# One decoder layer: windowed attention, RWKV mixing, gates and gated feed-forward

A Trainium2 kernel in Tile, and a series of changes to it. Each change is traced through the code, then its result is given.

The kernel runs 512 prompt positions and 8 sample positions, 520 columns in all, through one layer. Each projection other than those by `w_lora` loads a weight tile with `wload` into `raw`, splits it into `hi` and `lo` from a pool of two slots per tag, and multiplies it in two halves of 260 columns in `gemm_chunk`, which sums three products per k-tile in one PSUM bank. Attention and the RWKV part write their intermediate results to DRAM tiles such as `OTD`, `TD` and `TE` and read them back; the feed-forward part at the end reads `w_down` in three loads per output row. The tensor engine multiplies, the vector and scalar engines split, evacuate and normalise, and the gpsimd, sync and scalar queues issue the transfers. Waits between engines and queues come from the tracked reads and writes of each tile, a slot is reused only after all accesses to its old tile, and `Pinned` keeps matmuls and transposes in the order of the code.

## The inputs

The reference program's inputs, by name, type and shape:

~~~text
x_prompt: float32 [1, 512, 1024]
x_sample: float32 [8, 1, 1024]
cache_kv_g1: float32 [1, 8, 128, 2, 8, 64]
cache_kv_g2: float32 [1, 8, 512, 2, 8, 64]
cache_kv_g3: float32 [1, 8, 2048, 2, 8, 64]
state_shift: float32 [1, 8, 3360]
state_wkv: float32 [1, 8, 16, 64, 64]
norm_mix: float32 [1, 1024]
w_in: float32 [1, 1024, 10016]
mu_shift: float32 [1, 3360]
w0: float32 [1, 1024]
w2: float32 [1, 64, 1024]
a0: float32 [1, 1024]
a2: float32 [1, 64, 1024]
g2: float32 [1, 160, 1024]
k_k: float32 [1, 1024]
k_a: float32 [1, 1024]
r_k: float32 [1, 16, 64]
gn_w: float32 [1, 1024]
gn_b: float32 [1, 1024]
w_proj_a: float32 [1, 512, 1024]
w_proj_b: float32 [1, 1024, 1024]
w_out: float32 [1, 1024, 1024]
norm_ffn: float32 [1, 1024]
w_gate: float32 [1, 1024, 2816]
w_up: float32 [1, 1024, 2816]
w_down: float32 [1, 2816, 1024]
norm_final: float32 [1024]
~~~

## The kernel

This version passes the check below. Parts that the changes do not touch are left out, as marked.

~~~python
from contextlib import ExitStack
import numpy as np
import concourse.bass as bass
import concourse.tile as tile
from concourse import mybir
FP = mybir.dt.float32
FR = mybir.dt.float32r
I32 = mybir.dt.int32
AF = mybir.ActivationFunctionType
ALU = mybir.AluOpType
PSUM = bass.MemoryType.PSUM
DRAM = bass.MemoryType.DRAM
T = 512
NS = 8
NT = T + NS
CH = NT // 2
D = 1024
KD = D // 128
DFF = 2816
KF = DFF // 128
HB = 16
NP = HB // 2
HA = 8
C = 64
NC = T // C
TB = NT // 5
GROUPS = ((128, 1), (512, 4), (2048, 16))
PAST = 4096
RMS_EPS = 1e-6
GN_EPS = 64e-5
KAPPA = 0.5 * float(np.exp(-0.5))
NEG = -1.0e30
SHIFT0 = 4608
WAHEAD = 400
LATER = 4000
GATE0 = 7968
SLACK = 6
RATE = 1.0
PIN = True
def _tile_cols():
    cols = [np.arange(SHIFT0 + 3072, SHIFT0 + 3200), np.arange(SHIFT0 + 3200, SHIFT0 + 3328)]
    for g in range(3):
        for kind in range(3):
            for n in range(4):
                s = g * 1536 + kind * 512 + n * 128
                cols.append(np.arange(s, s + 128))
    for p in range(NP):
        for kind in range(3):
            s = SHIFT0 + kind * 1024 + p * 128
            cols.append(np.arange(s, s + 128))
    for n in range(16):
        s = GATE0 + n * 128
        cols.append(np.arange(s, s + 128))
    return np.stack(cols)
W_LORA, W_XG, W_ATT, W_RKV, W_GATE = 0, 1, 2, 38, 62
def _kt(w, n_out=128):
    k, n = w.shape
    return np.ascontiguousarray(
        w.reshape(k // 128, 128, n // n_out, n_out).transpose(2, 1, 0, 3)
    )
def _feat(v):
    return np.ascontiguousarray(v.reshape(-1, 128).T)
def _constants():
    c = {}
    c["ident"] = np.eye(128, dtype=np.float32)
    p = np.arange(128)
    c["bones"] = (p[:, None] // 64 == p[None, :] // 64).astype(np.float32)
    c["bsel"] = (p[:, None] // 64 == np.arange(2)[None, :]).astype(np.float32)
    s = (p % 64)[:, None]
# ... lines 70 to 155 left out
_OUTS = {
# ... lines 157 to 162 left out
def _assemble(r):
# ... lines 164 to 166 left out
    for g, (win, dil) in enumerate(GROUPS):
        o = r["o_kv"][g].reshape(2, HA, 64, NT)
        pr = o[..., :T]
        if g:
            pr = pr.copy()
            pr[0] = o[0, :, :, :T].reshape(HA, 64, 4, 128).transpose(0, 1, 3, 2).reshape(HA, 64, T)
        keep = min(win, T)
        kvp.append(np.ascontiguousarray(pr[..., T - keep:].transpose(3, 0, 1, 2)).reshape(1, 1, keep, 2, HA, 64))
        kvs.append(np.ascontiguousarray(o[..., T:].transpose(3, 0, 1, 2)).reshape(1, NS, 1, 2, HA, 64))
    sh = r["o_shift"]
    full = np.empty((9, 3360), np.float32)
    tiles = [np.arange(3072, 3200), np.arange(3200, 3328)]
    for p in range(NP):
        for kind in range(3):
            tiles.append(np.arange(kind * 1024 + p * 128, kind * 1024 + p * 128 + 128))
    for n, c in enumerate(tiles):
        full[:, c] = sh[:, n].T
# ... lines 184 to 190 left out
    return tuple(np.ascontiguousarray(o) for o in out)
def _bc(ap, shape):
    return ap.to_broadcast(shape)
def program(tc, I, O, dbg=None):
    nc = tc.nc
    V, S, G, E, SY = nc.vector, nc.scalar, nc.gpsimd, nc.tensor, nc.sync
    XQ = G
    class Pinned:
        def matmul(self, *a, **k):
            return tc.keep_in_program_order(nc.tensor.matmul(*a, **k))
        def transpose(self, *a, **k):
            return tc.keep_in_program_order(nc.tensor.transpose(*a, **k))
    if PIN:
        E = Pinned()
    ctx = ExitStack()
    uid = [0]
    def nm(s):
        uid[0] += 1
        return f"{s}_{uid[0]}"
    cp = ctx.enter_context(tc.tile_pool(name="const", bufs=1))
    wp = ctx.enter_context(tc.tile_pool(name="w", bufs=2))
    mmp = ctx.enter_context(tc.tile_pool(name="mm", bufs=4, space=PSUM))
    axp = ctx.enter_context(tc.tile_pool(name="ax", bufs=2, space=PSUM))
    chp = ctx.enter_context(tc.tile_pool(name="ch", bufs=2, space=PSUM))
    drp = ctx.enter_context(tc.tile_pool(name="dr", bufs=1, space=DRAM))
    def const(name, shape, src=None):
        t = cp.tile(shape, FP, name=name)
        G.dma_start(out=t[:], in_=I[src or name])
        return t
    def bank(pool=None, tag="ax"):
        return axp.tile([128, 512], FP, name=nm("ax"), tag="ax")
    def wload(ap, nk, cols=128):
        raw = wp.tile([128, KD, 128], FP, name=nm("raw"), tag="raw")
        hi = wp.tile([128, KD, 128], FR, name=nm("whi"), tag="whi")
        lo = wp.tile([128, KD, 128], FR, name=nm("wlo"), tag="wlo")
        pr = tc.cur_priority
        tc.cur_priority = max(0, pr - WAHEAD)
        SY.dma_start(out=raw[:, :nk, :cols], in_=ap)
        S.copy(out=hi[:, :nk, :cols], in_=raw[:, :nk, :cols])
        V.tensor_tensor(out=lo[:, :nk, :cols], in0=raw[:, :nk, :cols],
                        in1=hi[:, :nk, :cols].bitcast(FP), op=ALU.subtract)
        tc.cur_priority = pr
        return hi, lo
    def gemm_chunk(parts, c, cols=128, ps=None, stop=True):
        new = ps is None
        if new:
            ps = mmp.tile([128, 512], FP, name=nm("mm"), tag="mm")
        sl = slice(c * CH, c * CH + CH)
        n = len(parts)
        for i, (hi, lo, xh, xl, kw, kx) in enumerate(parts):
            a = hi[:, kw, :cols]
            xa = xh[kx][:, sl] if isinstance(xh, list) else xh[:, kx, sl]
            xb = xl[kx][:, sl] if isinstance(xl, list) else xl[:, kx, sl]
            E.matmul(ps[:cols, :CH], lhsT=a, rhs=xa, start=(new and i == 0), stop=False)
            E.matmul(ps[:cols, :CH], lhsT=a, rhs=xb, start=False, stop=False)
            E.matmul(ps[:cols, :CH], lhsT=lo[:, kw, :cols], rhs=xa, start=False, stop=(stop and i == n - 1))
        return ps
    def gemm_g(ap, nk, xh, xl, cols=128):
        hi, lo = wload(ap, nk, cols)
        parts = [(hi, lo, xh, xl, k, k) for k in range(nk)]
        out = []
        for c in range(2):
            out.append(gemm_chunk(parts, c, cols))
            yield
        return out
    def run(g):
        try:
            while True:
                next(g)
        except StopIteration as e:
            return e.value
    def gemm(*a):
        return run(gemm_g(*a))
    def woven(main, sides):
        acc = [0.0] * len(sides)
        alive = [True] * len(sides)
        def step(j):
            try:
                next(sides[j][0])
            except StopIteration:
                alive[j] = False
        i = 0
        for _ in main:
# ... lines 274 to 284 left out
    def rsqrt(pool, x, shape, pre):
        y = pool.tile(shape, FP, name=nm("rsy"), tag=pre + "rsy")
        t = pool.tile(shape, FP, name=nm("rst"), tag=pre + "rst")
        V.tensor_scalar(out=y[:].bitcast(I32), in0=x.bitcast(I32), scalar1=-0.5,
                        scalar2=1597463007.0, op0=ALU.mult, op1=ALU.add)
        for _ in range(3):
            V.tensor_tensor(out=t[:], in0=y[:], in1=y[:], op=ALU.mult)
            V.tensor_tensor(out=t[:], in0=t[:], in1=x, op=ALU.mult)
            V.tensor_scalar(out=t[:], in0=t[:], scalar1=-0.5, scalar2=1.5, op0=ALU.mult, op1=ALU.add)
            V.tensor_tensor(out=y[:], in0=y[:], in1=t[:], op=ALU.mult)
        return y
# ... lines 296 to 304 left out
    ones = cp.tile([128, 1], FP, name="ones")
    V.memset(ones[:], 1.0)
    omu = cp.tile([128, 27], FP, name="omu")
    V.tensor_scalar(out=omu[:], in0=mu[:], scalar1=-1.0, scalar2=1.0, op0=ALU.mult, op1=ALU.add)
    half = cp.tile([128, 4, 8], FP, name="half")
# ... lines 310 to 312 left out
    shout = cp.tile([128, 27, 9], FP, name="shout")
    V.memset(shout[:, 26], 0.0)
    def norm_stats(pool, acc, pre):
        st = bank()
        for b in range(5):
            E.matmul(st[:TB, b:b + 1], lhsT=acc[:, b * TB:(b + 1) * TB], rhs=ones[:], start=True, stop=True)
        v = pool.tile([TB, 5], FP, name=nm("nv"), tag=pre + "nv")
        V.tensor_scalar(out=v[:], in0=st[:TB, :5], scalar1=1.0 / D, scalar2=RMS_EPS, op0=ALU.mult, op1=ALU.add)
        r = rsqrt(pool, v[:], [TB, 5], pre)
        out = []
        for b0, b1 in ((0, 3), (3, 5)):
            pb = bank()
            for b in range(b0, b1):
                E.matmul(pb[:, (b - b0) * TB:(b - b0 + 1) * TB], lhsT=_bc(r[:, b:b + 1], [TB, 128]),
                         rhs=ident[:TB, :TB], start=True, stop=True)
            out.append((b0 * TB, b1 * TB, pb))
        return out
    def sumsq(pool, acc, x, k, pre):
        if k == 0:
            S.activation(out=acc, in_=x, func=AF.Square)
        else:
            q = pool.tile([128, NT], FP, name=nm("sq"), tag=pre + "sq")
            S.activation(out=q[:], in_=x, func=AF.Square)
            V.tensor_tensor(out=acc, in0=acc, in1=q[:], op=ALU.add)
    def split(pool, hi, lo, src, tag=None):
        S.copy(out=hi, in_=src)
        V.tensor_tensor(out=lo, in0=src, in1=hi.bitcast(FP), op=ALU.subtract)
    hctx = ExitStack()
    hp_ = hctx.enter_context(tc.tile_pool(name="h", bufs=1))
    hh = hp_.tile([128, KD, NT], FR, name="hh")
    hl = hp_.tile([128, KD, NT], FR, name="hl")
    with tc.tile_pool(name="n0", bufs=1, reuse_waits="tile") as n0, tc.tile_pool(name="n0b", bufs=2) as n0b:
        xt = n0.tile([128, KD, NT], FP, name="xt")
        for k in range(KD):
            SY.dma_start(out=xt[:, k], in_=I["xT"][:, k])
        acc = n0.tile([128, NT], FP, name="acc0")
# ... lines 349 to 351 left out
        for k in range(KD):
            t = n0b.tile([128, NT], FP, name=nm("hn"), tag="hn")
# ... lines 354 to 357 left out
    def win(n):
        return gemm(I["w_in"][n], KD, hh, hl)
    def win_g(n):
        return gemm_g(I["w_in"][n], KD, hh, hl)
    def evac(out, ps, rows=128):
        for c in range(2):
            S.copy(out=out[:rows, c * CH:(c + 1) * CH], in_=ps[c][:rows, :CH])
    gp_ = hctx.enter_context(tc.tile_pool(name="gate", bufs=2, reuse_waits="tile"))
    ep = hctx.enter_context(tc.tile_pool(name="early", bufs=1, reuse_waits="tile"))
    OAD = drp.tile([128, 4, NT], FP, name="OAD")
    OTD = drp.tile([128, 4, 3, T], FP, name="OTD")
    GTD = drp.tile([128, NP, NT], FP, name="GTD")
    BVD = drp.tile([128, NP, T], FP, name="BVD")
    OBD = drp.tile([128, NP, NT], FP, name="OBD")
    TAD = drp.tile([128, KD, NT], FP, name="TAD")
    GBD = drp.tile([128, KD, NT], FP, name="GBD")
    sp = hctx.enter_context(tc.tile_pool(name="sat", bufs=1, reuse_waits="tile"))
    def full(tag, bufs=1, dt=FP):
        return ep.tile([128, NT], dt, name=nm(tag), tag=tag, bufs=bufs)
    sg = ep.tile([128, 6, NP, NS], FP, name="sg")
    bvs = ep.tile([128, NP, NS], FP, name="bvs")
    gts = ep.tile([128, NP, NS], FP, name="gts")
    def attention():
        st = ExitStack()
        ap = st.enter_context(tc.tile_pool(name="att", bufs=1, reuse_waits="tile"))
        ap2 = st.enter_context(tc.tile_pool(name="att2", bufs=2, reuse_waits="tile"))
        rope = ap.tile([128, 2, NT], FP, name="rope")
        G.dma_start(out=rope[:], in_=I["rope"])
        amask = ap.tile([128, 512], FP, name="amask")
        G.dma_start(out=amask[:], in_=I["amask"])
        stat = sp.tile([128, 3, 2, 4, HA], FP, name="stat")
        late = []
        for g in range(3):
            dil = GROUPS[g][1]
            w0 = W_ATT + g * 12
            Q, K = [], []
            sga = sp.tile([128, 3, 4, NS], FP, name=nm("sga"), tag="sga", bufs=2)
            VT = ap2.tile([128, 4, HA, 64], FP, name=nm("VT"), tag="VT", bufs=2)
            for kind in range(3):
                for n in range(4):
                    ps = win(w0 + kind * 4 + n)
                    raw = ap2.tile([128, NT], FP, name=nm("raw"), tag="raw")
                    evac(raw, ps)
                    if kind < 2:
                        sw = ap2.tile([128, NT], FP, name=nm("sw"), tag="sw")
# ... lines 403 to 407 left out
                        qk = ap2.tile([128, NT], FP, name=nm("qk"), tag=f"qk{kind}", bufs=5)
                        if g == 0:
                            V.tensor_tensor(out=qk[:], in0=raw[:], in1=sw[:], op=ALU.add)
                        else:
                            def cl(t):
                                return t[:, :T].rearrange("p (l r) -> p r l", r=4)
                            V.tensor_tensor(out=qk[:, :T].rearrange("p (r l) -> p r l", r=4),
                                            in0=cl(raw), in1=cl(sw), op=ALU.add)
                            V.tensor_tensor(out=qk[:, T:], in0=raw[:, T:], in1=sw[:, T:], op=ALU.add)
                        (Q, K)[kind].append(qk)
                        src = qk
                        if kind == 1:
                            lo = T - 128 if g == 0 else 0
                            G.dma_start(out=O["o_kv"][g, 0, n, :, lo:], in_=qk[:, lo:])
                    else:
                        src = raw
                        lo = T - 128 if g == 0 else 0
                        G.dma_start(out=O["o_kv"][g, 1, n, :, lo:], in_=raw[:, lo:])
                        pt = bank()
                        for b in range(4):
                            cols = raw[:, b * 128:b * 128 + 128] if g == 0 else raw[:, b:T:4]
                            E.transpose(pt[:, b * 128:(b + 1) * 128], cols, ident[:])
                        S.copy(out=VT[:, :, 2 * n:2 * n + 2].rearrange("p b h d -> p b (h d)"),
                               in_=pt[:].rearrange("p (b x) -> p b x", b=4))
                    V.tensor_copy(out=sga[:, kind, n], in_=src[:, T:])
            for hp in range(4):
                nb = 7 if g == 0 else 4
                PT = ap2.tile([128, 2, 7, 128], FP, name=nm("PT"), tag="PT", bufs=1)
                for h2 in range(2):
                    h = 2 * hp + h2
                    r0 = h2 * 64
                    q, k = Q[hp][r0:r0 + 64], K[hp][r0:r0 + 64]
                    kw = 256 if g == 0 else 128
                    sm = ap2.tile([128, 4, kw], FP, name=nm("sm"), tag="sm", bufs=2)
                    nmx = ap2.tile([128, 4], FP, name=nm("nmx"), tag="nmx", bufs=4)
                    per = 512 // kw
                    for b0 in range(0, 4, per):
                        ps = bank()
                        for b in range(b0, b0 + per):
                            o = (b - b0) * kw
                            qb = q[:, b * 128:b * 128 + 128]
                            if g:
                                E.matmul(ps[:, o:o + 128], lhsT=qb, rhs=k[:, b * 128:b * 128 + 128], start=True, stop=True)
                                lo, m0 = 0, 256 if g == 1 else 384
                            elif b:
                                E.matmul(ps[:, o:o + 256], lhsT=qb, rhs=k[:, (b - 1) * 128:(b + 1) * 128], start=True, stop=True)
                                lo, m0 = 0, 0
                            else:
                                E.matmul(ps[:, o + 128:o + 256], lhsT=qb, rhs=k[:, 0:128], start=True, stop=True)
                                lo, m0 = 128, 128
                            V.tensor_tensor_reduce(out=sm[:, b, lo:], in0=ps[:, o + lo:o + kw],
                                                   in1=amask[:, m0:m0 + kw - lo], scale=1.0, scalar=-3.0e38,
                                                   op0=ALU.add, op1=ALU.max, accum_out=stat[:, g, 0, b, h:h + 1])
                    V.tensor_scalar_mul(out=nmx[:], in0=stat[:, g, 0, :, h], scalar1=-0.125)
                    for b in range(4):
                        lo = 128 if (g == 0 and b == 0) else 0
                        S.activation(out=sm[:, b, lo:], in_=sm[:, b, lo:], func=AF.Exp, scale=0.125,
                                     bias=nmx[:, b:b + 1], accum_out=stat[:, g, 1, b, h:h + 1])
                    blks = ([(0, 128)] + [(b, o) for b in range(1, 4) for o in (0, 128)]) if g == 0 else \
                        [(b, 0) for b in range(4)]
                    for i0 in range(0, nb, 4):
# ... lines 469 to 473 left out
                        V.tensor_copy(out=PT[:, h2, i0:i0 + m].rearrange("p a b -> p (a b)"), in_=ps[:, :m * 128])
                po = bank()
                for b in range(4):
                    for h2 in range(2):
                        h = 2 * hp + h2
                        o = po[h2 * 64:h2 * 64 + 64, b * 128:(b + 1) * 128]
                        if g == 0 and b:
                            E.matmul(o, lhsT=VT[:, b - 1, h], rhs=PT[:, h2, 2 * b - 1], start=True, stop=False)
                            E.matmul(o, lhsT=VT[:, b, h], rhs=PT[:, h2, 2 * b], start=False, stop=True)
                        else:
                            E.matmul(o, lhsT=VT[:, b, h], rhs=PT[:, h2, b], start=True, stop=True)
                ot = ap2.tile([128, T], FP, name=nm("ot"), tag="ot")
                if g == 0:
                    S.copy(out=ot[:], in_=po[:])
                else:
                    S.copy(out=ot[:].rearrange("p (l r) -> p r l", r=4),
                           in_=po[:].rearrange("p (r l) -> p r l", r=4))
                XQ.dma_start(out=OTD[:, hp, g], in_=ot[:])
            late.append(sample_group(g, sga))
            if g < 2:
                run(late.pop())
        st.close()
        return late, stat
    so = sp.tile([128, 3, 66], FP, name="so")
    first = sp.tile([128, 1], FP, name="first")
    G.dma_start(out=first[:], in_=I["first"])
    def sample_group(g, sga):
        ps = bank()
        for v in range(3):
            E.transpose(ps[:32, v * 128:(v + 1) * 128], sga[:, v].rearrange("p a b -> p (a b)"), ident[:])
        pv = ps[:32, :384].rearrange("p (v x) -> p v x", v=3)
        sv = sp.tile([128, 3, 64], FP, name=nm("sv"), tag="sv")
        for qd in range(4):
            h2 = qd % 2
            S.copy(out=sv[qd * 32:qd * 32 + 32], in_=pv[:, :, h2 * 64:h2 * 64 + 64])
        sc = sp.tile([128, 65], FP, name=nm("sc"), tag="sc")
        KR = 8
        for c in range(0, 64, KR):
            kt = sp.tile([128, KR, 64], FP, name=nm("kt"), tag="kt", bufs=2)
            G.dma_start(out=kt[:], in_=I["kcache"][g, :, c:c + KR])
            V.tensor_tensor(out=kt[:], in0=kt[:], in1=_bc(sv[:, 0].unsqueeze(1), [128, KR, 64]), op=ALU.mult)
            V.tensor_reduce(out=sc[:, c:c + KR], in_=kt[:], op=ALU.add, axis=mybir.AxisListType.X)
            yield
        t = sp.tile([128, 64], FP, name=nm("st"), tag="st")
        V.tensor_tensor(out=t[:], in0=sv[:, 1], in1=sv[:, 0], op=ALU.mult)
        V.tensor_reduce(out=sc[:, 64:65], in_=t[:], op=ALU.add, axis=mybir.AxisListType.X)
        V.tensor_reduce(out=so[:, g, 64:65], in_=sc[:], op=ALU.max, axis=mybir.AxisListType.X)
        nmx = sp.tile([128, 1], FP, name=nm("snm"), tag="snm")
        V.tensor_scalar_mul(out=nmx[:], in0=so[:, g, 64:65], scalar1=-0.125)
        S.activation(out=sc[:], in_=sc[:], func=AF.Exp, scale=0.125, bias=nmx[:])
        V.tensor_scalar(out=sc[:, 64:65], in0=sc[:, 64:65], scalar1=first[:], scalar2=None, op0=ALU.mult)
        V.tensor_reduce(out=so[:, g, 65:66], in_=sc[:], op=ALU.add, axis=mybir.AxisListType.X)
        for c in range(0, 64, KR):
            vt = sp.tile([128, KR, 64], FP, name=nm("vt"), tag="kt", bufs=2)
            G.dma_start(out=vt[:], in_=I["vcache"][g, :, c:c + KR])
            V.tensor_tensor(out=vt[:], in0=vt[:], in1=_bc(sc[:, 0:64].unsqueeze(1), [128, KR, 64]), op=ALU.mult)
            V.tensor_reduce(out=so[:, g, c:c + KR], in_=vt[:], op=ALU.add, axis=mybir.AxisListType.X)
            yield
        V.scalar_tensor_tensor(out=so[:, g, 0:64], in0=sv[:, 2], scalar=sc[:, 64:65], in1=so[:, g, 0:64],
                               op0=ALU.mult, op1=ALU.add)
    def sample_merge():
        yield
        e = sp.tile([128, 4], FP, name="sme")
# ... lines 537 to 545 left out
        s1 = sp.tile([64, 66], FP, name="s1")
        V.tensor_copy(out=s1[:], in_=so[64:128, 0])
        mx = sp.tile([64, 4], FP, name="smx")
# ... lines 549 to 553 left out
        os_ = sp.tile([64, 66], FP, name="os")
# ... lines 555 to 560 left out
        oas = sp.tile([128, 32], FP, name="oas")
# ... lines 562 to 565 left out
    def gate_tile(n):
        ps = yield from win_g(W_GATE + n)
        t = gp_.tile([128, NT], FP, name=nm("gt"), tag="g")
        for c in range(2):
            S.activation(out=t[:, c * CH:(c + 1) * CH], in_=ps[c][:, :CH], func=AF.Tanh, scale=0.5)
        return t
    def gate_b(n):
        t = yield from gate_tile(8 + n)
        G.dma_start(out=GBD[:, n], in_=t[:])
# ... lines 575 to 588 left out
    def rwkv(late, stat):
        st = ExitStack()
        rp = st.enter_context(tc.tile_pool(name="rw", bufs=1, reuse_waits="tile"))
        r2 = st.enter_context(tc.tile_pool(name="rw2", bufs=2, reuse_waits="tile"))
        Ex = rp.tile([128, NC, C + 1], FP, name="E")
        V.memset(Ex[:, :, 0:1], 1.0)
        QI = []
        for i in range(1):
            q = rp.tile([128, NC, 64], FP, name=f"QI{i}")
# ... lines 598 to 612 left out
        LW = ep.tile([128, NT], FR, name="LW")
        LA = ep.tile([128, NT], FR, name="LA")
        XGh = full("kkn", 1, FR)
        XGl = full("r", 1, FR)
        XS = full("v", 1, FR)
# ... lines 618 to 639 left out
        def lora_w(p):
            raw = ep.tile([128, 2, 128], FP, name=nm("lwr"), tag="lwr", bufs=2)
            SY.dma_start(out=raw[:], in_=I["w_lora"][p, :, 0:2])
            hi = ep.tile([128, 2, 128], FR, name=nm("lwh"), tag="lwh", bufs=1)
            lo = ep.tile([128, 2, 128], FR, name=nm("lwl"), tag="lwl", bufs=1)
            split(r2, hi[:], lo[:], raw[:])
            return hi, lo
        def gate_w(p):
            raw = ep.tile([128, 2, 128], FP, name=nm("lwr"), tag="lwr", bufs=2)
            SY.dma_start(out=raw[:], in_=I["w_lora"][p, :, 2:4])
            hi = ep.tile([128, 2, 128], FR, name=nm("lwh"), tag="lwh", bufs=1)
            lo = ep.tile([128, 2, 128], FR, name=nm("lwl"), tag="lwl", bufs=1)
            st3 = ep.tile([96, 128], FR, name=nm("lws"), tag="lws", bufs=1)
            split(r2, hi[:], lo[:], raw[:])
            S.copy(out=st3[:64], in_=raw[:64, 1])
            S.copy(out=st3[64:96], in_=lo[64:96, 1].bitcast(FP))
            return hi, lo, st3
        def small(prods):
            out = []
            for c in range(2):
                ps = bank()
                sl = slice(c * CH, (c + 1) * CH)
                for i, (w, xx) in enumerate(prods):
                    E.matmul(ps[:, :CH], lhsT=w, rhs=xx[:w.shape[0], sl], start=(i == 0), stop=(i == len(prods) - 1))
                out.append(ps)
            return out
        def prompt(ap):
            return ap[:, :T].rearrange("p (c t) -> p c t", c=NC)
        for p in range(NP):
            hi, lo, st3 = gate_w(p)
            pg = small([(hi[:, 0], XGh), (hi[:, 0], XGl), (lo[:, 0], XGh), (st3[:], XS)])
            t = gp_.tile([128, NT], FP, name=nm("gtt"), tag="g")
# ... lines 672 to 675 left out
        def pair(p):
# ... lines 677 to 695 left out
            PC = r2.tile([128, NC], FP, name=nm("PC"), tag="PC", bufs=4)
# ... lines 697 to 705 left out
            sv = r2.tile([TB, 10], FP, name=nm("kks"), tag="kks")
# ... lines 707 to 725 left out
            AR = r2.tile([128, NC, 2, C], FP, name=nm("AR"), tag="AR", bufs=4)
            BK = r2.tile([128, NC, 2, C], FP, name=nm("BK"), tag="BK", bufs=1)
# ... lines 728 to 732 left out
            GB = r2.tile([128, NC, 2 * C], FP, name=nm("GB"), tag="GB", bufs=4)
            GK = r2.tile([128, NC, 2 * C], FP, name=nm("GK"), tag="GK", bufs=4)
# ... lines 735 to 747 left out
            BT = r2.tile([128, NC, C], FP, name=nm("BT"), tag="BT", bufs=4)
            KT = r2.tile([128, NC, C], FP, name=nm("KT"), tag="KT", bufs=4)
# ... lines 750 to 760 left out
            VT = r2.tile([128, NC, C], FP, name=nm("VTr"), tag="VTr", bufs=4)
# ... lines 762 to 772 left out
            for c in range(2):
                sl = slice(c * CH, (c + 1) * CH)
                ps = bank()
                E.matmul(ps[:, :CH], lhsT=bones[:], rhs=rk[:, sl], start=True, stop=True)
                V.tensor_tensor(out=bv[:, sl], in0=v[:, sl], in1=ps[:, :CH], op=ALU.mult)
            V.tensor_scalar(out=bv[:], in0=bv[:], scalar1=feat[:, F_GNB, p:p + 1], scalar2=None, op0=ALU.add)
            for i, src in ((0, r), (2, k), (3, v), (4, kkn), (5, ta)):
                V.tensor_copy(out=sg[:, i, p], in_=src[:, T:])
            V.tensor_copy(out=bvs[:, p], in_=bv[:, T:])
            XQ.dma_start(out=BVD[:, p], in_=bv[:, :T])
            XQ.dma_start(out=O["o_shift"][:, n:n + 3], in_=shout[:, n:n + 3])
            st_.update(p=p, AR=AR, GB=GB, GK=GK, BT=BT, KT=KT, VT=VT, PC=PC)
            return st_
        def solve(ps2):
            TD = drp.tile([2, 4, NC, 32, 32], FP, name=nm("TD"))
            TE = drp.tile([2, 4, NC, 32, 32], FP, name=nm("TE"))
            for pl, s_ in enumerate(ps2):
                for q in range(4):
                    b = q % 2
                    XQ.dma_start(out=TD[pl, q].rearrange("c s t -> s c t"),
                                 in_=s_["GB"][q * 32:q * 32 + 32, :, b * 32:b * 32 + 32])
            LT = r2.tile([128, 32, 32], FP, name=nm("LT"), tag="LT", bufs=1)
            for a in range(2):
                XQ.dma_start(out=LT[a * 64:a * 64 + 64], in_=TD[:].rearrange("a q c s t -> (a q c) s t"))
            X = r2.tile([128, 16, 32], FP, name=nm("X"), tag="X", bufs=1)
            G.dma_start(out=X[:], in_=I["tinit"])
            for s in range(31):
                m = s // 2 + 1
                w = 31 - s
                t = r2.tile([128, 144], FP, name=nm("xt"), tag="xt", bufs=1)
                tv = t[:, :m * w].rearrange("p (m w) -> p m w", m=m)
                V.tensor_tensor(out=tv, in0=_bc(X[:, :m, s:s + 1], [128, m, w]),
                                in1=_bc(LT[:, s:s + 1, s + 1:], [128, m, w]), op=ALU.mult)
                V.tensor_tensor(out=X[:, :m, s + 1:], in0=X[:, :m, s + 1:], in1=tv, op=ALU.add)
                if s % 8 == 7:
                    yield
            te = TE[:].rearrange("a q c (j b) t -> (a q c) j b t", b=2)
            for a in range(2):
                XQ.dma_start(out=te[:, :, a], in_=X[a * 64:a * 64 + 64])
            for pl, s_ in enumerate(ps2):
                GB = s_["GB"]
                for q in range(4):
                    b = q % 2
                    XQ.dma_start(out=GB[q * 32:q * 32 + 32, :, b * 32:b * 32 + 32],
                                 in_=TE[pl, q].rearrange("c j t -> j c t"))
            for _ in range(SLACK):
                yield
            for pl, s_ in enumerate(ps2):
                GB = s_["GB"]
                T1 = r2.tile([128, NC, 32], FP, name=nm("T1"), tag="T1", bufs=1)
                V.transpose(out=T1[:], in_=GB[:, :, 0:32])
                ps = bank()
                for c in range(NC):
                    for h in range(2):
                        r0 = h * 64
                        E.matmul(ps[r0:r0 + 64, c * 32:c * 32 + 32], lhsT=GB[r0:r0 + 32, c, 0:64], rhs=T1[r0:r0 + 32, c],
                                 start=True, stop=True)
                yield
                qi = QI[0]
                V.tensor_copy(out=qi[:, :, 0:32], in_=ps[:, :256].rearrange("p (c x) -> p c x", c=NC))
                ps = bank()
                for c in range(NC):
                    for h in range(2):
                        r0 = h * 64
                        E.matmul(ps[r0:r0 + 64, c * 32:c * 32 + 32], lhsT=qi[r0 + 32:r0 + 64, c],
                                 rhs=GB[r0 + 32:r0 + 64, c, 32:64], start=True, stop=True)
                V.tensor_copy(out=GB[:, :, 32:64], in_=ps[:, :256].rearrange("p (c x) -> p c x", c=NC))
                yield
        def chain(ps2):
            Sp = [None, None]
            Y = [r2.tile([128, NC, C], FP, name=nm("Y"), tag="Y", bufs=2) for _ in ps2]
            W_, U_, Y_, S_ = (slice(j * 64, j * 64 + 64) for j in range(4))
            H = [slice(0, 64), slice(64, 128)]
            for c in range(NC):
                P, U = [], []
                for i, s_ in enumerate(ps2):
                    ps = chp.tile([128, 512], FP, name=nm("ch"), tag="ch")
# ... lines 850 to 855 left out
                    w = r2.tile([128, C], FP, name=nm("W"), tag="W", bufs=2)
# ... lines 857 to 859 left out
                for i, s_ in enumerate(ps2):
# ... lines 861 to 863 left out
                    u = r2.tile([128, C], FP, name=nm("U"), tag="U", bufs=2)
# ... lines 865 to 867 left out
                for i, s_ in enumerate(ps2):
# ... lines 869 to 873 left out
                    sn = r2.tile([128, C], FP, name=nm("S"), tag="S", bufs=4)
# ... lines 875 to 889 left out
            for i, s_ in enumerate(ps2):
# ... lines 891 to 893 left out
                mn = r2.tile([128, NC], FP, name=nm("gm"), tag="gm")
# ... lines 895 to 897 left out
                q = r2.tile([128, NC, C], FP, name=nm("gq"), tag="yf", bufs=1)
                S.activation(out=q[:], in_=y[:], func=AF.Square)
                vr = r2.tile([128, NC], FP, name=nm("gv"), tag="gv")
# ... lines 901 to 909 left out
                bvr = r2.tile([128, T], FP, name=nm("bvr"), tag="yf", bufs=1)
                XQ.dma_start(out=bvr[:], in_=BVD[:, p])
                yf = r2.tile([128, T], FP, name=nm("yf"), tag="Y", bufs=2)
# ... lines 913 to 918 left out
                br = r2.tile([128, T], FP, name=nm("br"), tag="yf", bufs=1)
# ... lines 920 to 922 left out
        def merge():
            ms = [r2.tile([8, 2, T], FP, name=nm("ms"), tag=t, bufs=4) for t in ("AR", "GB", "GK")]
# ... lines 925 to 935 left out
            mm_ = r2.tile([8, T], FP, name=nm("mmx"), tag="BT", bufs=4)
# ... lines 937 to 949 left out
            FD = drp.tile([8, 3, T], FP, name="FD")
# ... lines 951 to 954 left out
            for hp in range(4):
                acc = None
                for g in range(3):
                    oo = r2.tile([128, T], FP, name=nm("oo"), tag="KT", bufs=4)
                    XQ.dma_start(out=oo[:], in_=OTD[:, hp, g])
                    fb = r2.tile([128, T], FP, name=nm("fb"), tag="VTr", bufs=4)
# ... lines 961 to 963 left out
                    if g == 0:
                        acc = r2.tile([128, T], FP, name=nm("oac"), tag="BT", bufs=4)
# ... lines 966 to 971 left out
        def sample_wkv():
            sv = rp.tile([128, 6, 64], FP, name="svr")
# ... lines 974 to 981 left out
            R_, W_, K_, V_, KK_, U_ = range(6)
            ys = rp.tile([128, 64], FP, name="ys")
            for c in range(8):
                sl = slice(c * 8, c * 8 + 8)
                stt = sp.tile([128, 8, 64], FP, name=nm("ss"), tag="kt", bufs=2)
                XQ.dma_start(out=stt[:], in_=I["swkv"][:, sl])
                tm = r2.tile([128, 8, 64], FP, name=nm("sst"), tag="LT", bufs=1)
                sa = r2.tile([128, 8], FP, name=nm("sa"), tag="sa")
                def row(i):
                    return _bc(sv[:, i].unsqueeze(1), [128, 8, 64])
                def col(t):
                    return _bc(t.unsqueeze(2), [128, 8, 64])
# ... lines 994 to 1005 left out
            mn = rp.tile([128, 2], FP, name="ysm")
# ... lines 1007 to 1009 left out
            yq = rp.tile([128, 64], FP, name="ysq")
# ... lines 1011 to 1017 left out
            yt = rp.tile([128, NP, NS], FP, name="yst")
# ... lines 1019 to 1024 left out
        def seq(*gs):
            for g in gs:
                yield from g
        def group(gi, out, extra):
            for p in (2 * gi, 2 * gi + 1):
                out.append((yield from pair(p)))
            yield from extra
        def back(ps2):
            yield from solve(ps2)
            yield from chain(ps2)
# ... lines 1035 to 1042 left out
    def load_split(pool, src, n, name):
        hi = pool.tile([128, n, NT], FR, name=name + "h")
        lo = pool.tile([128, n, NT], FR, name=name + "l")
        for k in range(n):
            t = pool.tile([128, NT], FP, name=nm(name), tag=name + "t", bufs=2)
            SY.dma_start(out=t[:], in_=src[:, k])
            split(pool, hi[:, k], lo[:, k], t[:])
        return hi, lo
    rwkv(*attention())
    hctx.close()
    with tc.tile_pool(name="x2", bufs=1, reuse_waits="tile") as xp:
        x2 = xp.tile([128, KD, NT], FP, name="x2")
        SY.dma_start(out=x2[:], in_=I["xT"])
        acc = xp.tile([128, NT], FP, name="accf")
        with tc.tile_pool(name="mg", bufs=1, reuse_waits="tile") as gp:
            mh = gp.tile([128, KD, NT], FR, name="mh")
            ml = gp.tile([128, KD, NT], FR, name="ml")
            obh, obl = load_split(gp, OBD, KD, "ob")
            for n in range(KD):
                gb = gp.tile([128, NT], FP, name=nm("gb"), tag="gb", bufs=2)
                ta = gp.tile([128, NT], FP, name=nm("tal"), tag="tal", bufs=2)
# ... lines 1064 to 1072 left out
            for n in range(KD):
                po = gemm(I["w_out"][n], KD, mh, ml)
                for c in range(2):
                    sl = slice(c * CH, (c + 1) * CH)
                    V.tensor_tensor(out=x2[:, n, sl], in0=x2[:, n, sl], in1=po[c][:, :CH], op=ALU.add)
                sumsq(gp, acc[:], x2[:, n], n, "f")
        with tc.tile_pool(name="ff", bufs=1, reuse_waits="tile") as fp:
            fh = fp.tile([128, KF, NT], FR, name="fh")
            fl = fp.tile([128, KF, NT], FR, name="fl")
            with tc.tile_pool(name="h2", bufs=1, reuse_waits="tile") as hp2:
                h2h = hp2.tile([128, KD, NT], FR, name="h2h")
                h2l = hp2.tile([128, KD, NT], FR, name="h2l")
                banks = norm_stats(hp2, acc, "f")
                for k in range(KD):
                    t = hp2.tile([128, NT], FP, name=nm("hf"), tag="hf", bufs=2)
                    for a, b, pb in banks:
                        V.scalar_tensor_tensor(out=t[:, a:b], in0=x2[:, k, a:b], scalar=feat[:, F_FFN, k:k + 1],
                                               in1=pb[:, :b - a], op0=ALU.mult, op1=ALU.mult)
                    split(hp2, h2h[:, k], h2l[:, k], t[:])
                for n in range(KF):
                    pg = gemm(I["w_gate"][n], KD, h2h, h2l)
                    pu = gemm(I["w_up"][n], KD, h2h, h2l)
                    for c in range(2):
                        sl = slice(c * CH, (c + 1) * CH)
                        t = hp2.tile([128, CH], FP, name=nm("sl"), tag="sl", bufs=3)
                        S.activation(out=t[:], in_=pg[c][:, :CH], func=AF.Tanh, scale=0.5)
                        V.scalar_tensor_tensor(out=t[:], in0=t[:], scalar=1.0, in1=pg[c][:, :CH], op0=ALU.add, op1=ALU.mult)
                        V.tensor_tensor(out=t[:], in0=t[:], in1=pu[c][:, :CH], op=ALU.mult)
                        S.activation(out=fh[:, n, sl], in_=t[:], func=AF.Copy, scale=0.5)
                        V.scalar_tensor_tensor(out=fl[:, n, sl], in0=t[:], scalar=0.5, in1=fh[:, n, sl].bitcast(FP),
                                               op0=ALU.mult, op1=ALU.subtract)
            with tc.tile_pool(name="fo", bufs=1, reuse_waits="tile") as op:
                for n in range(KD):
                    po = [None, None]
                    for k0 in range(0, KF, 8):
                        nk = min(8, KF - k0)
                        hi, lo = wload(I["w_down"][n][:, k0:k0 + nk], nk)
                        parts = [(hi, lo, fh, fl, k, k0 + k) for k in range(nk)]
                        for c in range(2):
                            po[c] = gemm_chunk(parts, c, ps=po[c], stop=(k0 + nk == KF))
                    for c in range(2):
                        sl = slice(c * CH, (c + 1) * CH)
                        V.tensor_tensor(out=x2[:, n, sl], in0=x2[:, n, sl], in1=po[c][:, :CH], op=ALU.add)
                    sumsq(op, acc[:], x2[:, n], n, "o")
                banks = norm_stats(op, acc, "o")
                for k in range(KD):
                    for a, b, pb in banks:
                        V.scalar_tensor_tensor(out=x2[:, k, a:b], in0=x2[:, k, a:b], scalar=feat[:, F_FIN, k:k + 1],
                                               in1=pb[:, :b - a], op0=ALU.mult, op1=ALU.mult)
                    SY.dma_start(out=O["o_y"][:, k], in_=x2[:, k])
    ctx.close()
def kernel(**inputs):
    import concourse.bacc as _bacc
    import concourse.tile as _tile
    from concourse.bass_utils import run_bass_kernel_spmd as _run
    nc = _bacc.Bacc("TRN2", target_bir_lowering=False, num_devices=1)
    arrays = _layout(inputs)
    ins = {n: nc.dram_tensor(n, a.shape, mybir.dt.from_np(a.dtype), kind="ExternalInput").ap() for n, a in arrays.items()}
    outs = {n: nc.dram_tensor(n, s, FP, kind="ExternalOutput").ap() for n, s in _OUTS.items()}
    with _tile.TileContext(nc) as tc:
        program(tc, ins, outs)
    r = _run(nc, [arrays], core_ids=[0])
    return _assemble(r.results[0])
~~~

## The check

Each version is built for the chip and then run in the instruction-level simulator with its race detector on. The run must end, and the outputs must be finite and agree with the reference within bounds. A version can fail by a data race (a PSUM bank conflict among them), a semaphore race, a deadlock, NaN or inf, wrong values, a read of memory that it has not written, or a refusal by the build. The simulator fills memory that was never written with NaN and refuses most reads of bytes that still belong to an earlier tile. Tile gives a tile its slot at its first write; tiles of one tag take their slots in the order in which the code first writes them, while other ready work may be reordered; a deadlock over slots is found when the kernel is built.

## Change 1, to the kernel above

~~~diff
--- before.py
+++ after.py
@@ -36,7 +36,6 @@
 GATE0 = 7968
 SLACK = 6
 RATE = 1.0
-PIN = True
 def _tile_cols():
     cols = [np.arange(SHIFT0 + 3072, SHIFT0 + 3200), np.arange(SHIFT0 + 3200, SHIFT0 + 3328)]
     for g in range(3):
@@ -195,13 +194,6 @@
     nc = tc.nc
     V, S, G, E, SY = nc.vector, nc.scalar, nc.gpsimd, nc.tensor, nc.sync
     XQ = G
-    class Pinned:
-        def matmul(self, *a, **k):
-            return tc.keep_in_program_order(nc.tensor.matmul(*a, **k))
-        def transpose(self, *a, **k):
-            return tc.keep_in_program_order(nc.tensor.transpose(*a, **k))
-    if PIN:
-        E = Pinned()
     ctx = ExitStack()
     uid = [0]
     def nm(s):
@@ -231,19 +223,17 @@
                         in1=hi[:, :nk, :cols].bitcast(FP), op=ALU.subtract)
         tc.cur_priority = pr
         return hi, lo
-    def gemm_chunk(parts, c, cols=128, ps=None, stop=True):
-        new = ps is None
-        if new:
-            ps = mmp.tile([128, 512], FP, name=nm("mm"), tag="mm")
+    def gemm_chunk(parts, c, cols=128):
+        ps = mmp.tile([128, 512], FP, name=nm("mm"), tag="mm")
         sl = slice(c * CH, c * CH + CH)
         n = len(parts)
         for i, (hi, lo, xh, xl, kw, kx) in enumerate(parts):
             a = hi[:, kw, :cols]
             xa = xh[kx][:, sl] if isinstance(xh, list) else xh[:, kx, sl]
             xb = xl[kx][:, sl] if isinstance(xl, list) else xl[:, kx, sl]
-            E.matmul(ps[:cols, :CH], lhsT=a, rhs=xa, start=(new and i == 0), stop=False)
+            E.matmul(ps[:cols, :CH], lhsT=a, rhs=xa, start=(i == 0), stop=False)
             E.matmul(ps[:cols, :CH], lhsT=a, rhs=xb, start=False, stop=False)
-            E.matmul(ps[:cols, :CH], lhsT=lo[:, kw, :cols], rhs=xa, start=False, stop=(stop and i == n - 1))
+            E.matmul(ps[:cols, :CH], lhsT=lo[:, kw, :cols], rhs=xa, start=False, stop=(i == n - 1))
         return ps
     def gemm_g(ap, nk, xh, xl, cols=128):
         hi, lo = wload(ap, nk, cols)
@@ -789,11 +779,11 @@
             for pl, s_ in enumerate(ps2):
                 for q in range(4):
                     b = q % 2
-                    XQ.dma_start(out=TD[pl, q].rearrange("c s t -> s c t"),
+                    SY.dma_start(out=TD[pl, q].rearrange("c s t -> s c t"),
                                  in_=s_["GB"][q * 32:q * 32 + 32, :, b * 32:b * 32 + 32])
             LT = r2.tile([128, 32, 32], FP, name=nm("LT"), tag="LT", bufs=1)
             for a in range(2):
-                XQ.dma_start(out=LT[a * 64:a * 64 + 64], in_=TD[:].rearrange("a q c s t -> (a q c) s t"))
+                SY.dma_start(out=LT[a * 64:a * 64 + 64], in_=TD[:].rearrange("a q c s t -> (a q c) s t"))
             X = r2.tile([128, 16, 32], FP, name=nm("X"), tag="X", bufs=1)
             G.dma_start(out=X[:], in_=I["tinit"])
             for s in range(31):
@@ -808,7 +798,7 @@
                     yield
             te = TE[:].rearrange("a q c (j b) t -> (a q c) j b t", b=2)
             for a in range(2):
-                XQ.dma_start(out=te[:, :, a], in_=X[a * 64:a * 64 + 64])
+                SY.dma_start(out=te[:, :, a], in_=X[a * 64:a * 64 + 64])
             for pl, s_ in enumerate(ps2):
                 GB = s_["GB"]
                 for q in range(4):
@@ -1103,16 +1093,15 @@
                                                op0=ALU.mult, op1=ALU.subtract)
             with tc.tile_pool(name="fo", bufs=1, reuse_waits="tile") as op:
                 for n in range(KD):
-                    po = [None, None]
+                    parts = []
                     for k0 in range(0, KF, 8):
                         nk = min(8, KF - k0)
                         hi, lo = wload(I["w_down"][n][:, k0:k0 + nk], nk)
-                        parts = [(hi, lo, fh, fl, k, k0 + k) for k in range(nk)]
-                        for c in range(2):
-                            po[c] = gemm_chunk(parts, c, ps=po[c], stop=(k0 + nk == KF))
+                        parts += [(hi, lo, fh, fl, k, k0 + k) for k in range(nk)]
                     for c in range(2):
                         sl = slice(c * CH, (c + 1) * CH)
-                        V.tensor_tensor(out=x2[:, n, sl], in0=x2[:, n, sl], in1=po[c][:, :CH], op=ALU.add)
+                        po = gemm_chunk(parts, c)
+                        V.tensor_tensor(out=x2[:, n, sl], in0=x2[:, n, sl], in1=po[:, :CH], op=ALU.add)
                     sumsq(op, acc[:], x2[:, n], n, "o")
                 banks = norm_stats(op, acc, "o")
                 for k in range(KD):
~~~

The change removes the `Pinned` wrapper, moves the `TD`, `LT` and `te` transfers in `solve` from `XQ` to `SY`, and lets one `gemm_chunk` call per half run over all `w_down` loads. Two things are to be checked: whether the third `wload` can get `whi` and `wlo` slots while both halves still need the first load, and whether each moved transfer still waits for the data it reads.

`KF` is 22, so each row has loads of 8, 8 and 6 k-tiles, and loads 1 and 2 fill both `whi` and both `wlo` slots. Half 0 can run parts 0 to 15 and then needs load 3, whose `S.copy` waits for load 1's slot. Load 1's remaining readers are half 1's parts 0 to 7. `E` is now plain `nc.tensor`, so these matmuls, which are ready, may go ahead of half 0's part 16. Half 1 writes its own `mm` slot, one of four. Once they have run, load 1 is released and load 3 enters. Matmuls into one bank of a tile keep the order of the code without `Pinned`, here and in the other parts, because two matmuls into one bank within a tile get queue order. Each `ps` is 512 fp32 wide, one bank; by the Trainium skill's PSUM page a `start` clears bits only in its own bank, so interleaved halves do not disturb each other.

Eight `TD` transfers read `GB`, two `LT` transfers read `TD[:]`, and two `te` transfers read `X` after the `s` loop. These are tile accesses, so each reader gets a wait on its writers' completion, whichever queue issues it. The reload of `GB` on `XQ` waits for both `te` transfers on `SY` likewise. All are plain fp32 copies, which the skill's DMA page allows from the sync queue.

Verdict: it passes the check.

Result: the version passed the check.

## Change 2, to the kernel above

~~~diff
--- before.py
+++ after.py
@@ -241,9 +241,9 @@
             a = hi[:, kw, :cols]
             xa = xh[kx][:, sl] if isinstance(xh, list) else xh[:, kx, sl]
             xb = xl[kx][:, sl] if isinstance(xl, list) else xl[:, kx, sl]
-            E.matmul(ps[:cols, :CH], lhsT=a, rhs=xa, start=(new and i == 0), stop=False)
+            E.matmul(ps[:cols, :CH], lhsT=a, rhs=xa, start=(i == 0), stop=False)
             E.matmul(ps[:cols, :CH], lhsT=a, rhs=xb, start=False, stop=False)
-            E.matmul(ps[:cols, :CH], lhsT=lo[:, kw, :cols], rhs=xa, start=False, stop=(stop and i == n - 1))
+            E.matmul(ps[:cols, :CH], lhsT=lo[:, kw, :cols], rhs=xa, start=False, stop=(i == n - 1))
         return ps
     def gemm_g(ap, nk, xh, xl, cols=128):
         hi, lo = wload(ap, nk, cols)
~~~

The change makes the `start` and `stop` flags in `gemm_chunk` depend only on the position `i` within `parts`, no longer on `new` or the `stop` argument. Two things are to be checked: whether `ps` holds the sum over all three `w_down` loads when `x2` adds `po[c]`, and whether `stop=True` on the last product of each call leaves a bank that later calls can still extend.

For each row `n`, `gemm_chunk` is called per half with `k0` = 0, 8 and 16, on 8, 8 and 6 parts. `po[c]` is `None` at first, and from the second call on `ps=po[c]` hands in the same bank. `i` restarts at 0 in every call, so the first matmul of every call now has `start=True`. The Trainium skill's PSUM page says that such a matmul clears the written bits of its bank and overwrites the data it writes. All matmuls here write the same `ps[:cols, :CH]`, 260 columns. The second call therefore replaces the sum over k-tiles 0 to 7, and the third replaces the sum over 8 to 15.

`stop=True` at the end of each call does no harm here: the same page reports that the last-matmul flag has no observable effect on hardware, and the next call begins with `start=True` anyway. Calls through `gemm_g` use one call per bank and keep their flags.

When `x2` adds `po[c]`, it receives 18 of 66 products, k-tiles 16 to 21 only. Nothing raises an error, and `o_y` is stored with finite, wrong values.

Verdict: it gives wrong values.

Result: the version gave wrong values.

~~~text
output 0 (1, 512, 1024): relative error 3.193e-01 (under 2e-2 is asked for); farthest at (0, 187, 2): 0.23416921496391296 for 1.833646297454834
output 1 (8, 1, 1024): relative error 2.894e-01 (under 2e-2 is asked for); farthest at (5, 0, 634): 0.922434389591217 for -0.3661388158798218
output 2 (1, 1, 128, 2, 8, 64): relative error 4.399e-07 (under 2e-2 is asked for); farthest at (0, 0, 44, 1, 7, 42): -0.40543195605278015 for -0.4054291248321533
output 3 (1, 1, 512, 2, 8, 64): relative error 4.404e-07 (under 2e-2 is asked for); farthest at (0, 0, 332, 1, 2, 33): -2.1965174674987793 for -2.1965136528015137
output 4 (1, 1, 512, 2, 8, 64): relative error 4.404e-07 (under 2e-2 is asked for); farthest at (0, 0, 2, 1, 0, 54): -2.4316792488098145 for -2.4316823482513428
[cut]
~~~

## Change 3, on top of change 1

~~~diff
--- before.py
+++ after.py
@@ -194,6 +194,12 @@
     nc = tc.nc
     V, S, G, E, SY = nc.vector, nc.scalar, nc.gpsimd, nc.tensor, nc.sync
     XQ = G
+    class Pinned:
+        def matmul(self, *a, **k):
+            return tc.keep_in_program_order(nc.tensor.matmul(*a, **k))
+        def transpose(self, *a, **k):
+            return tc.keep_in_program_order(nc.tensor.transpose(*a, **k))
+    E = Pinned()
     ctx = ExitStack()
     uid = [0]
     def nm(s):
@@ -779,11 +785,11 @@
             for pl, s_ in enumerate(ps2):
                 for q in range(4):
                     b = q % 2
-                    SY.dma_start(out=TD[pl, q].rearrange("c s t -> s c t"),
+                    XQ.dma_start(out=TD[pl, q].rearrange("c s t -> s c t"),
                                  in_=s_["GB"][q * 32:q * 32 + 32, :, b * 32:b * 32 + 32])
             LT = r2.tile([128, 32, 32], FP, name=nm("LT"), tag="LT", bufs=1)
             for a in range(2):
-                SY.dma_start(out=LT[a * 64:a * 64 + 64], in_=TD[:].rearrange("a q c s t -> (a q c) s t"))
+                XQ.dma_start(out=LT[a * 64:a * 64 + 64], in_=TD[:].rearrange("a q c s t -> (a q c) s t"))
             X = r2.tile([128, 16, 32], FP, name=nm("X"), tag="X", bufs=1)
             G.dma_start(out=X[:], in_=I["tinit"])
             for s in range(31):
@@ -798,7 +804,7 @@
                     yield
             te = TE[:].rearrange("a q c (j b) t -> (a q c) j b t", b=2)
             for a in range(2):
-                SY.dma_start(out=te[:, :, a], in_=X[a * 64:a * 64 + 64])
+                XQ.dma_start(out=te[:, :, a], in_=X[a * 64:a * 64 + 64])
             for pl, s_ in enumerate(ps2):
                 GB = s_["GB"]
                 for q in range(4):
~~~

The change sends every `E.matmul` and `E.transpose` through `Pinned`, which keeps them in program order, and returns the `TD`, `LT` and `te` transfers in `solve` to `XQ`. Two things are to be checked: whether the `TD`, `LT` and `te` transfers each follow the writes they read, and whether the `whi` and `wlo` slots for the third `w_down` load can be freed under the fixed matmul order.

`XQ` is `G`. The eight `TD` transfers read `GB`, the two `LT` transfers read all of `TD[:]`, and the `te` transfers read `X` after its last update in the `s` loop. Every one of these is a tracked tile access, so each waits for the completion of its writers; the change of queue removes no wait. This place holds.

In the last loop `parts` collects 22 entries from three loads before `po = gemm_chunk(parts, c)` runs for `c` = 0 and then 1. Half 0 issues 66 matmuls over parts 0 to 21, then half 1 issues its 66, and `Pinned` fixes that order. Tag `whi` has two slots, held by loads 1 and 2.

The circle closes in row 0. Half 0's part 16 needs load 3's `hi`. Its `S.copy` needs a `whi` slot. The earliest slot to come free is load 1's, whose last readers are half 1's parts 0 to 7. Those stand behind half 0's part 16 in the pinned order. Load 2 is held the same way by half 1's parts 8 to 15. Neither slot is released, so the build finds a deadlock.

Verdict: it deadlocks.

Result: the version deadlocked.

~~~text
DeadlockException: Deadlock detected!
Tile whi_2182_15230 (needed by I-15233, InstTensorCopy from kernel.py::227) is waiting for a slot of tag 'whi' of pool 'w' (bufs=2); all of that tag's slots are held by whi_2176_15218, whi_2179_15224.
Tile raw_2189_15378 (needed by I-15381, InstDMACopy from kernel.py::226) is waiting for a slot of tag 'raw' of pool 'w' (bufs=2); all of that tag's slots are held by raw_2181_15229, raw_2186_15372.
If the tiles on a line above must be live at the same time, raise bufs= for their tag or give some of them another tag.
  line 1127, in kernel: with _tile.TileContext(nc) as tc:
~~~
